# A change to a kernel

A Trainium2 kernel in raw Bass. Each change is traced through the code before it is run; then its result is given, and at the end why.

## The inputs

From the reference program:

~~~python
D_MODEL = 1024
BATCH = 1
SEQ = 256
DEPTH = 1
HEAD_DIM = 64
D_MIX = D_MODEL
MOBA_HEADS = (D_MIX // 2) // HEAD_DIM
NSA_HEADS = (D_MIX // 2) // HEAD_DIM
NSA_KV_GROUPS = 2
MOBA_BLOCK = 256
MOBA_TOPK = 3
MOBA_QCHUNK = 32
NSA_CMP_LEN = 32
NSA_CMP_STRIDE = 16
NSA_CMP_HIDDEN = 256
NSA_SLC_BLOCK = 64
NSA_SLC_TOPN = 16
NSA_WINDOW = 512
NSA_QCHUNK = 64
NSA_N_GATES = 3
REL_BUCKETS = 32
REL_MAX_EXACT = REL_BUCKETS // 2
REL_MAX_DIST = 128
N_BIAS_HEADS = MOBA_HEADS + NSA_HEADS
D_FF = 2816
RMS_EPS = 1e-6
PROJ_SIZES = (MOBA_HEADS * HEAD_DIM,) * 3 + (NSA_HEADS * HEAD_DIM,) + (NSA_KV_GROUPS * HEAD_DIM,) * 6 + (NSA_HEADS * NSA_N_GATES,)
D_IN_PROJ = sum(PROJ_SIZES)
PROJ_SPLITS = tuple(int(s) for s in np.cumsum(PROJ_SIZES)[:-1])
MIX_WIDTH = D_MODEL
PLE_DIM = 256
DA_WIDTH = MIX_WIDTH // 2
DA_HEADS = 4
DA_V_DIM = DA_WIDTH // DA_HEADS
DA_HEAD_DIM = DA_V_DIM // 2
ROT_DIM = DA_HEAD_DIM // 4
ROPE_THETA = 500000.0
Q_BLOCK = 128
HG_HEADS = 4
CHUNK = 64
def setup_inputs(seed=0):
    out = dict(first_inputs(seed))
    for name, value in second_inputs(seed + 1).items():
        if name != "x":
            out[name + "_2"] = value
    return out
def setup_inputs(seed=0):
    import zlib
    import numpy as np
    out = dict(_drawn_inputs(seed))
    spreads = {}
    factors = {'cmp_pos_k': 3.38,
     'lam_q1_2': 6.765,
     'lam_k1_2': 5.739,
     'lam_q2_2': 174.272,
     'hg_lb_gamma_2': 3.766,
     'hg_norm_g_2': 2.847,
     'ffn_conv_b_2': 6.377,
     'norm_ple_g_2': 21.254,
     'lam_k2_2': 64.0,
     'da_subln_g_2': 3.359,
     'norm_ffn_g_2': 2.862}
    for name, (base, spread) in spreads.items():
        noise = np.random.default_rng([zlib.crc32(name.encode()), seed]).standard_normal(out[name].shape)
        drawn = base * np.exp(spread * noise) if base else spread * noise
        out[name] = jnp.asarray(drawn.astype(out[name].dtype))
    for name, factor in factors.items():
        out[name] = (out[name] * factor).astype(out[name].dtype)
    return out
~~~

## The kernel

This version passes the check below. Parts that the changes do not touch are left out, as marked.

~~~python
import math
from contextlib import ExitStack
import numpy as np
import concourse.bass as bass
from concourse import mybir
F32 = mybir.dt.float32
F32R = mybir.dt.float32r
BF16 = mybir.dt.bfloat16
I32 = mybir.dt.int32
ALU = mybir.AluOpType
ACT = mybir.ActivationFunctionType
AX = mybir.AxisListType
P = 128
S = 256
# ... lines 15 to 19 left out
STEPS = DFF // HID
HD = 64
UNIT = 1024
RING = 6
# ... lines 24 to 26 left out
N_CMP = 15
# ... lines 28 to 43 left out
U_IN2 = U_FFN2 + 6 * STEPS
# ... lines 45 to 59 left out
INNER = 5
NBLK = P // 4
C_OUTER = C_LEVEL + INNER * NBLK
C_BUCKET = C_OUTER + 2 * P
REV = 384
# ... lines 65 to 73 left out
        same = (i[:, None] // (2 * h)) == (i[None, :] // (2 * h))
# ... lines 75 to 90 left out
def program(nc, t, out):
    ctx = ExitStack()
    with ctx:
# ... lines 94 to 96 left out
        def sem(name):
            if name not in sems:
                sems[name] = ctx.enter_context(nc.semaphore(name))
            return sems[name]
        raw = sb("w_raw", RING * UNIT)
        whi = sb("w_hi", RING * UNIT, F32R)
        wlo = sb("w_lo", RING * UNIT, F32R)
# ... lines 104 to 118 left out
        ARENA = 19800
        arena = sb("arena", ARENA)
        bank = [ctx.enter_context(nc.psum_tensor(f"bank{i}", [P, 512], F32)) for i in range(8)]
        def av(off, shape, p0=0, np_=P, tensor=arena, row=ARENA):
            n = 1
            for s_ in shape:
                n *= s_
            dims, step = [], n
            for s_ in shape:
                step //= s_
                dims.append([step, s_])
            return bass.AP(tensor=tensor[:].tensor, offset=p0 * row + off, ap=[[row, np_]] + dims)
        def raw_ap(tensor, row, off, dims, p0=0, np_=P):
            return bass.AP(tensor=tensor[:].tensor, offset=p0 * row + off, ap=[[row, np_]] + dims)
# ... lines 133 to 169 left out
        STG2 = a2.take(2 * 1024)
        HQ = a2.take(2 * 1024)
        HK = a2.take(2 * 1024)
        TA = a2.take(2 * 1024)
        TB = a2.take(1024)
        QT0 = a2.take(1024)
        AT = a2.take(2048)
# ... lines 177 to 179 left out
        DKT = a2.take(1024)
        DV = a2.take(1024)
        DE = a2.take(1024)
        DW = a2.take(512)
# ... lines 184 to 190 stand in the diff
                16: (sg, 2 * HID, 256), 32: (sg, 2 * HID, 384), 64: (sg, 2 * HID, 448)}
        lam_in = hb[:, 256:512]
        subln = hb[:, 768:896]
        posi = sb("posi", M, I32)
# ... lines 195 to 244 left out
        QUAD_SQ = ((cv[:, :], sg[:, :]), (av(DE, [512]), av(DE + 512, [512])))
        LEVELS_AT = {(4, 0): (0, 1), (4, 1): (2, 3), (4, 2): (4,), (4, 3): (5,), (5, 0): (6,), (5, 1): (7,),
                     (5, 2): (8,), (5, 3): (9,), (6, 0): (10, 11), (6, 1): (12, 13), (6, 2): (14, 15), (6, 3): (16, 17)}
        def both_ways(off, n, h):
            return raw_ap(arena, ARENA, off, [[2 * h, n // (2 * h)], [1024 + h, 2], [1, h]])
        def grown(base, pr, h):
            if h == 64:
                return raw_ap(arena, ARENA, base + pr * 512, [[1024 + h + P, 2], [S, 2], [1, h]])
            return raw_ap(arena, ARENA, base + pr * 512, [[1024 + h, 2], [2 * h, 256 // h], [1, h]])
        def growth(pr, h, keys):
# ... lines 255 to 257 left out
            if h == 64:
                return raw_ap(tensor, row, off + o + pr * 512 // h + 1, [[step + 2, 2], [4, 2], [0, h]])
            return raw_ap(tensor, row, off + o + pr * 512 // h + 1, [[step, 2], [2, 256 // h], [0, h]])
        def bias_of(h, n):
            return raw_ap(arena, ARENA, BIAS + h * S + n - 1, [[-1, n]])
# ... lines 263 to 270 left out
        row_loads.append((rows_b, 0, 66, t["ffn_conv_w_2"].rearrange("a j (k p) -> (a j k) p", p=P)))
        row_loads.append((rows_b, 66, 22, t["ffn_conv_b_2"].rearrange("a (k p) -> (a k) p", p=P)))
        ROW_LOADS = len(row_loads)
        def x_rows(c):
            m, n = divmod(c, 2)
# ... lines 276 to 287 stand in the diff
        OUT1_ORDER = ((0, 2), (0, 3), (0, 0), (1, 2), (1, 3), (1, 0), (0, 1), (1, 1))
        NX_BASE = {1: 0, 2: 4, 3: 8, 4: 16, 5: 20}
        block = ctx.enter_context(nc.Block())
        @block.sync
        def _(sp):
            def room(u):
                sp.wait_ge(*lo_ready(u - RING + 1))
            def dst(slot):
                return raw[:, slot * UNIT:(slot + 1) * UNIT]
# ... lines 297 to 310 left out
            def ffn(base, wg, wu, wd, first=False, ple=None):
                for j in range(4):
                    if base + j >= RING:
                        room(base + j)
                    load_gu((base + j) % RING, wg, wu, j, slice(0, HID))
# ... lines 316 to 319 left out
                last = base + 6 * STEPS - 2
                if ple is not None:
                    room(U_PLES[0])
                    load_down(U_PLES[0] % RING, ple, slice(0, P))
                    last = U_LAST3
                for b in range(2):
                    u = last + b
                    room(u)
                    load_down(u % RING, wd, slice((2 * STEPS - 2 + b) * P, (2 * STEPS - 1 + b) * P))
# ... lines 329 to 331 left out
            def step(base, wg, wu, wd, i, first=False):
                for j in range(6):
                    slot = (base + 4 + j) % RING
                    if not first or 4 + j >= RING:
                        sp.wait_ge(sem("lo_done"), i * 6 - lo_shift(base) + (base + 4 + j - 6 - RING + 1))
# ... lines 337 to 386 left out
        def _(pe):
# ... lines 388 to 393 left out
            def k_unit(slot, j, banks, w=512, at=None, tiles=range(M)):
                at = j if at is None else at
                wh = whi[:, slot * UNIT:(slot + 1) * UNIT].rearrange("p (k n) -> p k n", k=2)
                wl = wlo[:, slot * UNIT:(slot + 1) * UNIT].rearrange("p (k n) -> p k n", k=2)
                for m in tiles:
                    for kk in range(2):
                        k = 2 * at + kk
                        last = three(bank[banks[m]][:, 0:w], xT(xhi, k, m), xT(xlo, k, m),
                                     wh[:, kk, 0:w], wl[:, kk, 0:w], (j, kk) == (0, 0), (j, kk) == (3, 1))
                if M - 1 in tiles:
                    last.then_inc(sem("w_used"), 1)
# ... lines 405 to 427 left out
            def tile_passes(u, banks, w=512, ready=None, nrm=None, between=None):
                for m in range(M):
                    for j in range(4):
# ... lines 431 to 437 left out
                        for kk in range(2):
                            k = 2 * j + kk
                            last = three(bank[banks[m]][:, 0:w], xT(xhi, k, m), xT(xlo, k, m),
                                         wh[:, kk, 0:w], wl[:, kk, 0:w], (j, kk) == (0, 0), (j, kk) == (3, 1))
                        if m == M - 1:
                            last.then_inc(sem("w_used"), 1)
                        elif j == 3:
                            last.then_inc(sem("tile0_full"), 1)
# ... lines 446 to 485 left out
            def ffn(f, base):
# ... lines 487 to 504 left out
                def gate_up(i):
                    for j in range(4):
                        pe.wait_ge(sem("lo_done"), i * 6 - lo_shift(base) + (base + 4 + j - 6 + 1))
# ... lines 508 to 512 left out
                def down(i, first=False, last=False):
                    for b in range(2):
# ... lines 515 to 519 left out
                        pe.wait_ge(sem("lo_done"), i * 6 - lo_shift(base) + (base + 4 + 4 + b - 6 + 1))
# ... lines 521 to 559 left out
            def ffn_conv(base):
# ... lines 561 to 573 left out
                def gate_up(i):
                    for j in range(4):
                        pe.wait_ge(sem("lo_done"), i * 6 - lo_shift(base) + (base + 4 + j - 6 + 1))
# ... lines 577 to 579 left out
                def down(i, first=False):
                    for b in range(2):
                        if b == 0:
                            pe.wait_ge(sem("hlo_done"), i + n0)
                        pe.wait_ge(sem("lo_done"), i * 6 - lo_shift(base) + (base + 4 + 4 + b - 6 + 1))
# ... lines 585 to 670 left out
            for s_, base in ((0, U_CK), (1, U_CV)):
                pe.wait_ge(sem("z_done"), s_ + 1)
                for j in range(4):
                    u = base + j
                    pe.wait_ge(*lo_ready(u + 1))
                    for kk in range(4):
# ... lines 677 to 679 left out
                        last = three(bank[4 + s_][0:30, 0:256], hhi[:, zs], hlo[:, zs],
                                     whi[:, c:c + 256], wlo[:, c:c + 256], k == 0, k == 15)
                    last.then_inc(sem("w_used"), 1)
# ... lines 683 to 848 left out
            for s_ in range(24 + 2):
# ... lines 850 to 853 left out
                for i, m, at in OUT_AT:
                    if at == s_:
# ... lines 856 to 869 left out
            def tgroup2(g, p):
# ... lines 871 to 873 left out
                for q in range(2):
                    for m in range(M):
                        src = av(STG2 + STG2_AT[p] * 1024 + m * 512 + (2 * (g % 2) + q) * P, [P])
                        mm = pe.transpose(bank[2 + g % 2][:, q * S + m * P:q * S + (m + 1) * P], src, ident)
                mm.then_inc(sem("t2_full"), 1)
            def level(n):
                L, pr = divmod(n, 2)
                b = bank[4 + pr]
# ... lines 882 to 888 stand in the diff
                    pe.wait_ge(sem("hq_init"), 1)
                else:
                    pe.wait_ge(sem("grown_dve"), 2 * (L - 2) + pr + 1)
                if 1 <= L <= 7:
                    pe.wait_ge(sem("kmix_done"), n - 1)
                if L == 8:
                    pe.wait_ge(sem("grown_pool") if pr else sem("grown_k"), 7)
                if L == 1:
                    pe.wait_ge(sem("at0_done"), pr + 1)
                elif L >= 2:
                    pe.wait_ge(sem("at_done"), n - 3)
                for hh in range(2):
                    hd = 2 * pr + hh
                    for blk in range(2):
                        at = hd * S + blk * P
                        if L <= INNER:
# ... lines 905 to 916 stand in the diff
                            mm = pe.matmul(b[:, c:c + P], av(KMIX[pr] + hh * S + blk * P, [P]), both_ways(HQ + at, P, h),
                                           start=True, stop=True)
                            continue
                        if blk == 0:
                            k, q = av(HK + hd * S, [P]), av(HQ + 1024 + hd * S + P, [P])
                        else:
                            k, q = av(HK + 1024 + hd * S + P, [P]), av(HQ + hd * S, [P])
                        c = (2 * hh + blk) * P
                        mm = pe.matmul(b[:, c:c + P], k, q, start=True, stop=True)
                mm.then_inc(sem("lv_full"), 1)
# ... lines 927 to 937 left out
            def da_turn(h):
# ... lines 939 to 941 left out
                for k in range(2):
                    for m in range(M):
                        mm = pe.transpose(bank[2 + h % 2][:, k * S + m * P:k * S + (m + 1) * P],
                                          av(DW + m * S + k * P, [P]), ident)
                mm.then_inc(sem("dwt_full"), 1)
            def hg_out():
                pe.wait_ge(sem("at_done"), 14)
                pe.wait_ge(sem("at8_done"), 2)
                pe.wait_ge(sem("pk_done"), 14)
                for m in range(M):
                    for hd in range(4):
                        for k in range(2):
                            mm = pe.matmul(bank[4 + m][:, hd * P:(hd + 1) * P],
                                           av(AT + hd * 512 + k * S + m * P, [P]),
# ... lines 956 to 1041 left out
        def _(act):
            def split(v):
# ... lines 1044 to 1049 left out
                act.activation(whi[:, slot * UNIT:(slot + 1) * UNIT], raw[:, slot * UNIT:(slot + 1) * UNIT],
                               ACT.Copy).then_inc(sem("hi_done"), 1)
            def split_step(base, i, j):
# ... lines 1053 to 1056 left out
                act.activation(whi[:, slot * UNIT:(slot + 1) * UNIT], raw[:, slot * UNIT:(slot + 1) * UNIT],
                               ACT.Copy).then_inc(sem("hi_done"), 1)
            def norm_hi(n, chunks=range(4)):
                for c in chunks:
                    act.wait_ge(sem("xg_done"), 4 * n + c + 1)
                    act.activation(chunk_T(xhi, c), chunk_T(xg, c), ACT.Copy).then_inc(sem("xhi_done"), 1)
# ... lines 1063 to 1080 left out
            def ffn(f, base):
# ... lines 1082 to 1087 left out
                def h_hi(i):
                    act.wait_ge(sem("t_full"), i + n0)
                    act.activation(hhi[:, :], bank[6][:, :], ACT.Copy).then_inc(sem("hhi_done"), 1)
# ... lines 1091 to 1122 left out
            def ffn_conv(base):
# ... lines 1124 to 1138 left out
                def conv_hi(i):
# ... lines 1140 to 1142 left out
                    act.activation(hhi[:, :], cv[:, :], ACT.Copy).then_inc(sem("hhi_done"), 1)
# ... lines 1144 to 1152 left out
                act.activation(hb[:, 0:512], bank[0][:, :], ACT.Copy, scale=sm(RSTD)).then_inc(sem("h_done"), 1)
# ... lines 1154 to 1161 left out
                act.activation(chunk_T(xhi, 3), bank4(6), ACT.Copy).then_inc(sem("phi_done"), 1)
# ... lines 1163 to 1193 left out
            def staged(p, u_end):
# ... lines 1195 to 1198 left out
                if p == 0:
                    act.activation(av(VW, [P]), b[:, 128:256], ACT.Copy, scale=r)
                    act.activation(sm(GATES, 24), b[:, 256:280], ACT.Copy, scale=r).then_inc(sem("gates_raw"), 1)
                    act.activation(av(STG, [2, 2, HD]), dup(b, 0, 2), ACT.Copy, scale=r).then_inc(sem("pj_done"), 1)
                elif p == 1:
                    act.activation(av(VS, [P]), b[:, 384:512], ACT.Copy, scale=r)
                    act.activation(av(STG, [6, 2, HD]), dup(b, 0, 6), ACT.Copy, scale=r).then_inc(sem("pj_done"), 1)
                elif p == 7:
                    act.activation(av(VA, [512]), b[:, :], ACT.Copy, scale=r).then_inc(sem("pj_done"), 1)
                else:
                    act.activation(av(STG, [512]), b[:, :], ACT.Copy, scale=r).then_inc(sem("pj_done"), 1)
            for p, u in ((0, U_KW), (1, U_KC), (2, U_QB)):
                for j in range(3):
                    split(u + j + RING)
                    if p == 2 and j == 2:
                        act.wait_ge(sem("zf_done"), 2)
                        act.activation(hhi[:, 0:480], av(Z, [480]), ACT.Copy).then_inc(sem("zhi_done"), 1)
# ... lines 1216 to 1226 left out
            for s_, u in ((0, U_CK), (1, U_CV)):
                for j in range(4):
                    split(u + j + RING)
                if s_ == 0:
                    act.wait_ge(sem("zf_done"), 4)
                    act.wait_ge(sem("w_used"), U_CK + 4)
                    act.activation(hhi[:, 0:480], av(Z + 480, [480]), ACT.Copy).then_inc(sem("zhi_done"), 1)
# ... lines 1234 to 1256 left out
            def early_hi():
                act.wait_ge(sem("late_full"), 1)
                act.activation(hhi[:, :], bank[2][:, :], ACT.Copy).then_inc(sem("late_hi"), 1)
            def late_hi():
                act.wait_ge(sem("late_full"), 2)
                act.activation(xhi[:, 6 * S:8 * S], bank[2][:, :], ACT.Copy).then_inc(sem("late_hi"), 1)
            def pair_hi(k):
                act.wait_ge(sem("pair_full"), k + 1)
                act.activation(xhi[:, k * S:(k + 1) * S], bank[3][:, 0:S], ACT.Copy).then_inc(sem("pair_hi"), 1)
            def beside(s_):
                if s_ == 2:
                    act.wait_ge(sem("hidt_full"), 2)
                    for ht in range(2):
                        act.activation(av(HIDV + 120 * ht, [2, 4, N_CMP]),
                                       raw_ap(bank[3], 512, 30 * ht, [[N_CMP, 2], [0, 4], [1, N_CMP]]),
                                       ACT.Copy).then_inc(sem("hidv_done"), 1)
# ... lines 1273 to 1275 left out
                if s_ == 9:
                    act.wait_ge(sem("cmp_full"), 4)
                    act.activation(av(CET, [S], 0, 120), bank[2][0:120, 0:S], ACT.Copy).then_inc(sem("cet_done"), 1)
# ... lines 1279 to 1333 left out
            def sigmoids(g):
# ... lines 1335 to 1338 left out
                act.activation(av(HK + (0 if fwd else 1024) + (g % 2) * 512, [512]), bank[2 + g % 2][:, :],
                               ACT.Sigmoid, scale=-1.0).then_inc(sem(f"t2_done{g % 2}"), 1)
            def da_exp(h):
                for i in range(2):
# ... lines 1343 to 1345 left out
                    for m in range(M):
                        act.activation(av(DE + i * 512 + m * S, [S]), bank[6 + i][:, m * S:(m + 1) * S],
# ... lines 1348 to 1356 left out
            def weights_turned(h):
                act.wait_ge(sem("dwt_full"), h + 1)
                act.activation(av(DWT + 512 * h, [512]), bank[2 + h % 2][:, :], ACT.Copy).then_inc(sem("dwt_done"), 1)
            def ot_hi(i):
                act.wait_ge(sem("ot_full"), i + 1)
                act.activation(chunk_T(xhi, OT_CHUNKS[i]), bank4(OT_BANKS[i]), ACT.Copy).then_inc(sem("ohi_done"), 1)
            def turned2(g):
                act.wait_ge(sem("t2_full"), g + 1)
                o = {6: DQT, 7: DQT + 512, 8: DKT, 9: DKT + 512}[g]
                act.activation(av(o, [512]), bank[2 + g % 2][:, :], ACT.Copy).then_inc(sem(f"t2_done{g % 2}"), 1)
            def key_mix(n):
                L, pr = divmod(n, 2)
                if not 1 <= L <= 7:
                    return
                if L == 1:
                    act.wait_ge(sem("k_done"), 8)
                else:
                    act.wait_ge(sem("grown_pool") if pr else sem("grown_k"), L - 1)
                    act.wait_ge(sem("lv_full"), n - 1)
                h = 1 << (L - 1)
                act.activation(av(KMIX[pr], [256 // h, 2, h]), both_ways(HK + pr * 512, 512, h), ACT.Copy
                               ).then_inc(sem("kmix_done"), 1)
            def same_place(pr):
                act.wait_ge(sem("lv_full"), pr + 1)
                act.activation(av(ATN + pr * 4 * NBLK, [4 * NBLK]), bank[4 + pr][:, 0:4 * NBLK], ACT.Copy
# ... lines 1382 to 1392 stand in the diff
                               bank[4 + pr][:, :].rearrange("p (a b c) -> p a b c", a=2, b=2), ACT.Copy
                               ).then_inc(sem("at8_done"), 1)
            for p in range(8):
# ... lines 1396 to 1403 stand in the diff
                        staged2(p)
                    if k == 5:
                        quad_root(0)
                    if k == 6:
                        da_exp(3)
                        weights_turned(2)
                        continue
                    if k == 7:
                        continue
                    if (p, j) not in ((0, 0), (0, 1), (0, 2)):
                        split(U_IN2 + 4 * p + j + RING)
# ... lines 1415 to 1427 left out
                    if k == 3:
                        across(0)
                        across(1)
                    if k in (2, 4):
# ... lines 1432 to 1437 stand in the diff
                        quad_squares(0)
            for i in range(2):
                ot_hi(i)
            split(U_IN2 + 30 + RING)
            weights_turned(3)
            split(U_IN2 + 31 + RING)
# ... lines 1444 to 1473 left out
            def gate(n, m):
                act.activation(av(STG2 + 512 * (2 * n + m), [512]), bank[2 + 2 * n + m][:, :], ACT.Sigmoid,
# ... lines 1476 to 1505 left out
        def _(dve):
            def split(v):
# ... lines 1508 to 1510 left out
                dve.wait_ge(sem("hi_done"), v + 1)
                dve.tensor_tensor(wlo[:, s_], raw[:, s_], whi[:, s_].bitcast(F32), ALU.subtract
                                  ).then_inc(sem("lo_done"), 1)
            def split_step(base, i, j):
                v0 = base + 4 + j
                s_ = slice((v0 % RING) * UNIT, (v0 % RING + 1) * UNIT)
                dve.wait_ge(sem("hi_done"), i * 6 + (v0 + 1))
                dve.tensor_tensor(wlo[:, s_], raw[:, s_], whi[:, s_].bitcast(F32), ALU.subtract
                                  ).then_inc(sem("lo_done"), 1)
# ... lines 1520 to 1529 left out
            def rstd(n):
                dve.wait_ge(sem("ss_done"), 2 * n + 2)
                dve.tensor_scalar(sm(MS, 2), sm(SS, 2), 1.0 / D, EPS, ALU.mult, ALU.add).then_inc(sem("ms_done"), 1)
# ... lines 1533 to 1575 left out
            def ffn_conv(base):
                n0 = STEPS * 2
                def scaled_halves(i):
                    dve.wait_ge(sem("hlo_done"), i + n0)
                    dve.wait_ge(sem("w_used"), i * 6 + (base + 2))
                    for b in range(2):
                        dve.tensor_tensor(hb[:, b * 512:(b + 1) * 512].rearrange("p (k n) -> p k n", k=2),
                                          bank[b][:, :].rearrange("p (k n) -> p k n", k=2),
                                          raw_ap(arena, ARENA, ROW, [[0, 2], [1, S]]), ALU.mult).then_inc(sem("h_done"), 1)
# ... lines 1585 to 1690 left out
            def small_values():
                dve.tensor_tensor(mx, g0[:, :, 0, :], g0[:, :, 1, :], ALU.max).then_inc(sem("lbs"), 1)
                chain("lbs", 1)
                for l in range(2):
                    dve.tensor_tensor(tmp[:, :, l, :], g0[:, :, l, :], mx, ALU.subtract).then_inc(
# ... lines 1696 to 1700 left out
                dve.tensor_reduce(sm(LAMT, 2), l4[:, :, 0, :], AX.X, ALU.add).then_inc(sem("lamt"), 1)
            def angles():
# ... lines 1703 to 1710 left out
                dve.tensor_scalar(kk, ang, 1.0 / (2 * math.pi), ROUND, ALU.mult, ALU.add).then_inc(sem("trig"), 1)
                chain("trig", 3)
                dve.tensor_scalar(kk, kk, ROUND, None, ALU.subtract).then_inc(sem("trig"), 1)
                chain("trig", 4)
                for n, part in enumerate(TWO_PI):
                    dve.scalar_tensor_tensor(ang, kk, -part, ang, ALU.mult, ALU.add).then_inc(sem("trig"), 1)
                    chain("trig", 5 + n)
                dve.tensor_scalar(rc, ang, math.pi / 2, None, ALU.add).then_inc(sem("trig"), 1)
# ... lines 1719 to 1721 left out
                dve.tensor_tensor(rc, rc, gt, ALU.add).then_inc(sem("trig"), 1)
                chain("trig", 10)
                dve.tensor_scalar(sm(TRIG, 32), sm(TRIG, 32), PI_LOW, -PI_LOW, ALU.min, ALU.max).then_inc(sem("trig"), 1)
            def small_values_end():
# ... lines 1726 to 1734 left out
                dve.tensor_scalar(sm(OML, 8), sm(LB, 8), -1.0, 1.0, ALU.mult, ALU.add).then_inc(sem("lb_done"), 1)
                chain("exp_pre", 2)
                dve.tensor_tensor(sm(LAM), sm(LAMT + 1), sm(LAMT), ALU.subtract).then_inc(sem("lamt"), 1)
                chain("lamt", 3)
                dve.tensor_scalar(sm(LAM), sm(LAM), LAMBDA_INIT, None, ALU.subtract).then_inc(sem("lam_done"), 1)
# ... lines 1740 to 1764 left out
            def z(s_):
                dve.wait_ge(sem("tg_done"), 2 + s_)
                src = (KC, VC)[s_]
                for e in range(2):
                    i0 = raw_ap(arena, ARENA, src + e, [[2, 16], [S, 2], [16, N_CMP]], 64 * e, 64)
# ... lines 1770 to 1814 left out
            def cmp_softmax():
                dve.wait_ge(sem("cmp_full"), 3)
                dve.wait_ge(sem("bias_in"), 16 * BIAS_LOADS)
                for m, n in ((0, 7), (1, N_CMP)):
                    for e in range(2):
                        dve.tensor_tensor(raw_ap(arena, ARENA, CS + 120 * m + N_CMP * e, [[2 * N_CMP, 4], [1, n]]),
                                          raw_ap(bank[2 + e], 512, 60 * m, [[N_CMP, 4], [1, n]]),
                                          raw_ap(arena, ARENA, BIAS + (8 + e) * S + 96 + P * m, [[2 * S, 4], [-16, n]]),
                                          ALU.add).then_inc(sem("cs_raw"), 1)
# ... lines 1824 to 1828 left out
                dve.tensor_tensor(av(CS, [16, N_CMP]), av(CS, [16, N_CMP]),
                                  raw_ap(small, 512, CMX, [[1, 16], [0, N_CMP]]), ALU.subtract).then_inc(sem("cs_done"), 1)
            def cmp_weights():
                dve.wait_ge(sem("ce_done"), 1)
                dve.tensor_reduce(sm(CDEN, 16), av(CE, [16, N_CMP]), AX.X, ALU.add).then_inc(sem("cd"), 1)
# ... lines 1834 to 1848 left out
            def cmp_add():
                dve.wait_ge(sem("oc_done"), 2)
                dve.wait_ge(sem("o_done"), 10)
                for m in range(M):
                    o = xg[:, m * D + 512:m * D + 896]
                    dve.tensor_tensor(o, o, av(OC + 512 * m, [384]), ALU.add).then_inc(sem("oc_added"), 1)
# ... lines 1855 to 1878 left out
            def o_out(a):
# ... lines 1880 to 1888 left out
                elif a < 16:
# ... lines 1890 to 1894 left out
                    for m in range(M):
                        o = xg[:, m * D + 512 + h * HD:m * D + 512 + (h + 1) * HD]
                        more = o if which else av(OC + 512 * m + h * HD, [HD])
                        last = dve.scalar_tensor_tensor(o, b[:, REV + m * HD:REV + (m + 1) * HD],
                                                        sm(CF + 2 * a + m), more, ALU.mult, ALU.add)
                    last.then_inc(sem("o_done"), 1)
# ... lines 1901 to 2004 left out
            def staged2(p):
                if p in (3, 4, 5):
                    return
                dve.wait_ge(sem("w_used"), U_IN2 + 4 * p + 4)
# ... lines 2009 to 2013 left out
            def turned2(g):
                dve.wait_ge(sem("t2_full"), g + 1)
                dve.tensor_copy(av(QT0 + 512 * g, [512]), bank[2 + g % 2][:, :]).then_inc(sem(f"t2_done{g % 2}"), 1)
            def forget(g):
                z = 0 if g < 4 else 1
                dve.wait_ge(sem("sig_done"), g - 1)
                for q in range(2):
                    hd = 2 * (g % 2) + q
                    o = av(TA + (1024 if z == 0 else 0) + hd * S, [S])
                    dve.tensor_scalar(o, o, sm(OML + 4 * z + hd), sm(LB + 4 * z + hd), ALU.mult, ALU.add
                                      ).then_inc(sem("f_done"), 1)
            def hg_prepare():
# ... lines 2026 to 2028 left out
                dve.tensor_tensor(av(HQ, [2, 1024]), av(TA, [2, 1024]), raw_ap(arena, ARENA, QT0, [[0, 2], [1, 1024]]),
# ... lines 2030 to 2041 left out
            def level(n):
                L, pr = divmod(n, 2)
                if not 1 <= L <= 7:
                    return
                h = 1 << (L - 1)
                if n == 2:
                    dve.wait_ge(sem("con3_in"), 16)
                dve.wait_ge(sem("lv_full"), n + 1)
                if L >= 2:
                    dve.wait_ge(sem("grown_dve"), 2 * (L - 2) + pr + 1)
                dve.tensor_tensor(grown(HQ, pr, h), grown(HQ, pr, h), growth(pr, h, False), ALU.mult
                                  ).then_inc(sem("grown_dve"), 1)
# ... lines 2054 to 2060 stand in the diff
                    dve.copy_predicated(av(ATN + pr * 4 * NBLK, [4, NBLK]),
                                        raw_ap(con, C_ALL, C_LEVEL + (L - 1) * NBLK, [[0, 4], [1, NBLK]]).bitcast(I32),
                                        bank[4 + pr][:, 0:4 * NBLK].rearrange("p (a c) -> p a c", a=4)
                                        ).then_inc(sem("at_done"), 1)
                    return
                dve.copy_predicated(raw_ap(arena, ARENA, AT + pr * 1024, [[512, 2], [384, 2], [1, P]]),
# ... lines 2067 to 2072 stand in the diff
                    return
                h = 1 << (L - 1)
# ... lines 2075 to 2081 stand in the diff
                dve.tensor_tensor(grown(HK, 0, h), grown(HK, 0, h), growth(0, h, True), ALU.mult
                                  ).then_inc(sem("grown_k"), 1)
            def da_max(h):
                for i in range(2):
                    dve.wait_ge(sem("ds_full"), 2 * h + i + 1)
# ... lines 2087 to 2089 left out
            def da_weights(h):
# ... lines 2091 to 2098 left out
                for m in range(M):
                    dve.scalar_tensor_tensor(av(DW + m * S, [S]), av(DE + 512 + m * S, [S]), sm(DRC + 4 * h + 2 + m),
                                             av(DE + m * S, [S]), ALU.mult, ALU.add).then_inc(sem("dw_done"), 1)
# ... lines 2102 to 2105 left out
            def quad_sums(k):
                for m in range(M):
                    dve.wait_ge(sem("sq_done"), 2 * k + m + 1)
                    dve.tensor_reduce(sm(QSS + 8 * k + 4 * m, 4), QUAD_SQ[k][m].rearrange("p (h d) -> p h d", h=4),
                                      AX.X, ALU.add).then_inc(sem("qss_done"), 1)
                dve.wait_ge(sem("qss_done"), 2 * k + 2)
                if k:
                    dve.wait_ge(sem("deps_done"), 1)
                    dve.scalar_tensor_tensor(sm(QMS + 8, 8), sm(QSS + 8, 8), 1.0 / P, sm(DEPS, 8), ALU.mult, ALU.add
                                             ).then_inc(sem("qms_done"), 1)
                else:
                    dve.tensor_scalar(sm(QMS, 8), sm(QSS, 8), 1.0 / P, EPS, ALU.mult, ALU.add
# ... lines 2118 to 2141 left out
            def ot_lo(i):
                dve.wait_ge(sem("ohi_done"), i + 1)
                c = OT_CHUNKS[i]
                dve.tensor_tensor(chunk_T(xlo, c), bank4(OT_BANKS[i]), chunk_T(xhi, c).bitcast(F32), ALU.subtract
# ... lines 2146 to 2148 left out
            for p in range(8):
                for j in range(4):
                    k = 4 * (p - 6) + j
                    levels = LEVELS_AT.get((p, j), ())
                    if (p, j) == (4, 1):
                        levels = ()
                    if k in (1, 2):
                        for n in levels:
                            grow_keys(n)
                        for n in levels:
                            level(n)
                        levels = ()
                    if k == 3:
                        staged2(6)
                        split(U_IN2 + 26 + RING)
# ... lines 2164 to 2166 left out
                    if k == 5:
                        quad_sums(0)
                        continue
                    if k == 6:
                        quad_scale(0)
                        da_max(3)
                        quad_gain(0)
                        continue
                    if j == 3 and p != 6:
                        staged2(p)
# ... lines 2177 to 2187 stand in the diff
                        g = T2_AT[p, j][0]
                        turned2(g) if p == 1 else forget(g)
# ... lines 2190 to 2202 stand in the diff
                split(U_IN2 + j + RING)
            quad_sums(1)
            quad_scale(1)
            quad_gain(1)
            for j in range(2):
# ... lines 2208 to 2242 left out
            def gated(n, m):
# ... lines 2244 to 2247 left out
                dve.tensor_tensor(x_chunk(2 * m + n), x_chunk(2 * m + n), g, ALU.add).then_inc(sem("nx_ready"), 1)
            def last_mean(m):
                dve.wait_ge(sem("ss_last"), 3 + m)
                dve.tensor_tensor(sm(SS + m), sm(SQ + 2 * m), sm(SQ + 2 * m + 1), ALU.add).then_inc(sem("ms_sum"), 1)
                dve.wait_ge(sem("ms_sum"), m + 1)
                dve.tensor_scalar(sm(MS + m), sm(SS + m), 1.0 / D, EPS, ALU.mult, ALU.add).then_inc(sem("ms_done"), 1)
# ... lines 2254 to 2271 left out
        def _(pool):
# ... lines 2273 to 2307 left out
            for u in range(PL0, PL1):
                c = slice((u % RING) * UNIT, (u % RING + 1) * UNIT)
                pool.wait_ge(sem("hi_done"), u + 1)
                pool.tensor_tensor(wlo[:, c], raw[:, c], whi[:, c].bitcast(F32), ALU.subtract
                                   ).then_inc(sem("lo_pool"), 1)
# ... lines 2313 to 2315 left out
            for z in range(2):
                for g in range(2):
                    pool.wait_ge(sem(f"t2_done{g}"), 2 + z)
                    for q in range(2):
                        hd = 2 * g + q
# ... lines 2321 to 2327 stand in the diff
                pool.wait_ge(sem("pk_done"), 2 * (p + 1))
                x1, x2 = (raw_ap(arena, ARENA, base + o, [[512, 2], [HD, 8], [1, 8]]) for o in (0, 8))
                c, s_ = (raw_ap(small, 512, o, [[8, 2], [0, 8], [1, 8]]) for o in (COS, SIN))
                r = [av(ROT + 128 * i, [2, 8, 8]) for i in range(4)]
                if n:
                    pool.wait_ge(sem("rot_done"), 6 * n)
                for i, (a_, b_) in enumerate(((x1, c), (x2, s_), (x2, c), (x1, s_))):
                    pool.tensor_tensor(r[i], a_, b_, ALU.mult).then_inc(sem("rot_done"), 1)
                pool.wait_ge(sem("rot_done"), 6 * n + 4)
                pool.tensor_tensor(x1, r[0], r[1], ALU.subtract).then_inc(sem("rot_done"), 1)
                pool.tensor_tensor(x2, r[2], r[3], ALU.add).then_inc(sem("rot_done"), 1)
            def grow(L):
                h = 1 << (L - 1)
# ... lines 2341 to 2352 stand in the diff
                grow(L)
            pool.wait_ge(sem("vec_in"), 32)
            for m in range(M):
                pool.wait_ge(sem("pk_done"), 11 + m)
                o = av(HGS + 512 * m, [4, P])
                pool.tensor_tensor(o, o, raw_ap(hb, 1024, 896, [[0, 4], [1, P]]), ALU.mult).then_inc(sem("hgs_done"), 1)
            lo(4)
            for m in range(M):
                pool.dma_start(av(PIN + m * 256, [256]), t["p_2"][0, 0, m * P:(m + 1) * P, :]).then_inc(sem("p_in"), 16)
# ... lines 2362 to 2387 left out
~~~

## The check

Each version is built for the chip and then run in the instruction-level simulator with its race detector on. The run must end, and the outputs must be finite and agree with the reference within bounds. A version can fail by a data race, a semaphore race, a deadlock, NaN or inf, wrong values, a read of memory that it has not written, or a refusal by the build. The simulator fills memory that was never written with NaN and refuses most reads of bytes that still belong to an earlier tile.

## Change 1, to the kernel above

~~~diff
--- before.py
+++ after.py
@@ -184,7 +184,7 @@
         ATN = a2.take(8 * NBLK)
         DWT = TA
         KMIX = (DV, DV + 512)
-        KSUM, ROT, PIN = DE, DW, STG2
+        ROT, PIN = DW, STG2
         ROW = QT0
         PLE_BANK = {(0, 0): 0, (1, 0): 1, (0, 1): 6, (1, 1): 7}
         T_AT = {1: (arena, ARENA, TA), 2: (arena, ARENA, TB), 4: (cv, 2 * S, 0), 8: (sg, 2 * HID, 0),
@@ -276,12 +276,15 @@
             return t["x"][0, m * P:(m + 1) * P, n * 512:(n + 1) * 512]
         TILE0_FFN, TILE0_OUT, TILE0_GATE = (1, 3, 6), {U_OUT2: 5}, (7, 8)
         PL0, PL1 = U_QA[1] + RING, U_OUT1 + 6
+        POOLED = tuple(range(PL0, PL1)) + (U_IN2 + 20, U_IN2 + 21)
+        def pooled(u):
+            return sum(w < u for w in POOLED)
         def lo_ready(u):
-            if PL0 < u <= PL1:
-                return sem("lo_pool"), u - PL0
-            return sem("lo_done"), u if u <= PL0 else u - (PL1 - PL0)
+            if u - 1 in POOLED:
+                return sem("lo_pool"), pooled(u)
+            return sem("lo_done"), u - pooled(u)
         def lo_shift(base):
-            return PL1 - PL0 if base >= PL1 else 0
+            return pooled(base)
         FILL_AT = (0, 1, 2, 3, 4, 4, 5, 6, 7, 8, 9, 9, 10, 11, 12, 13, 14, 14, 15, 16, 16, 17)
         OUT_AT = ((0, 0, 18), (0, 1, 19), (1, 0, 20), (1, 1, 21), (3, 0, 22), (4, 0, 23), (2, 0, 24), (2, 1, 24))
         OUT1_BANK = {(0, 0): 0, (0, 1): 1, (1, 0): 2, (1, 1): 5}
@@ -882,7 +885,7 @@
                 if L == 0:
                     if pr == 0:
                         pe.wait_ge(sem("pk_done"), 8)
-                    pe.wait_ge(sem("ksum_done"), 1)
+                    pe.wait_ge(sem("k_done"), 8)
                     pe.wait_ge(sem("t2_done0"), 1)
                     pe.wait_ge(sem("t2_done1"), 1)
                 elif L == 1:
@@ -905,12 +908,17 @@
                             c = (2 * hh + blk) * NBLK
                             for j in range(4):
                                 a_, i0 = at + j * NBLK, j * NBLK
+                                o = b[i0:i0 + NBLK, c:c + NBLK]
                                 if L == 0:
-                                    k, q = av(KSUM + a_, [NBLK]), av(QT0 + a_, [NBLK])
+                                    pe.matmul(o, av(HK + a_, [NBLK]), av(QT0 + a_, [NBLK]), start=True, stop=False)
                                 else:
-                                    k = av(KMIX[pr] + hh * S + blk * P + i0, [NBLK])
-                                    q = both_ways(HQ + a_, NBLK, 1 << (L - 1))
-                                mm = pe.matmul(b[i0:i0 + NBLK, c:c + NBLK], k, q, start=True, stop=True)
+                                    mm = pe.matmul(o, av(KMIX[pr] + hh * S + blk * P + i0, [NBLK]),
+                                                   both_ways(HQ + a_, NBLK, 1 << (L - 1)), start=True, stop=True)
+                            if L == 0:
+                                for j in range(4):
+                                    a_, i0 = at + j * NBLK, j * NBLK
+                                    mm = pe.matmul(b[i0:i0 + NBLK, c:c + NBLK], av(HK + 1024 + a_, [NBLK]),
+                                                   av(QT0 + a_, [NBLK]), start=False, stop=True)
                             continue
                         if 1 <= L <= 7:
                             h, c = 1 << (L - 1), (2 * hh + blk) * P
@@ -1382,11 +1390,11 @@
                                ).then_inc(sem("at0_done"), 1)
             def spread():
                 act.wait_ge(sem("at_done"), 2 * INNER)
-                for j in range(4):
+                for j in range(2):
                     last = act.activation(raw_ap(arena, ARENA, AT + j * NBLK, [[512, 4], [384, 2], [1, NBLK]],
                                                  j * NBLK, NBLK),
                                           av(ATN, [4, 2, NBLK], j * NBLK, NBLK), ACT.Copy)
-                last.then_inc(sem("at0_done"), 1)
+                last.then_inc(sem("at_spread"), 1)
             def across(pr):
                 act.wait_ge(sem("lv_full"), 17 + pr)
                 act.activation(raw_ap(arena, ARENA, AT + pr * 1024 + P, [[512, 2], [P, 2], [1, P]]),
@@ -1396,8 +1404,6 @@
                 for j in range(4):
                     k = 4 * (p - 6) + j
                     if k in (1, 2):
-                        if k == 1:
-                            spread()
                         for n in LEVELS_AT[p, j]:
                             key_mix(n + 2)
                     if j == 3 and p != 6:
@@ -1432,6 +1438,8 @@
                         weights_turned(k // 2 - 1)
                     if k == 2:
                         staged2(6)
+                    if k == 0:
+                        spread()
                     if k in (0, 2, 4):
                         da_exp(k // 2)
                     if k == 4:
@@ -2054,7 +2062,7 @@
                 if L == 1:
                     dve.wait_ge(sem("at0_done"), pr + 1)
                 elif L == INNER + 1:
-                    dve.wait_ge(sem("at0_done"), 3)
+                    dve.wait_ge(sem("at_spread"), 3)
                 else:
                     dve.wait_ge(sem("at_done"), n - 3)
                 if L <= INNER:
@@ -2067,6 +2075,12 @@
                                     raw_ap(con, C_ALL, C_OUTER + (L - INNER - 1) * P, [[0, 2], [0, 2], [1, P]]).bitcast(I32),
                                     bank[4 + pr][:, :].rearrange("p (a b c) -> p a b c", a=2, b=2)
                                     ).then_inc(sem("at_done"), 1)
+            def spread():
+                dve.wait_ge(sem("at_done"), 2 * INNER)
+                for j in range(2, 4):
+                    dve.tensor_copy(raw_ap(arena, ARENA, AT + j * NBLK, [[512, 4], [384, 2], [1, NBLK]],
+                                           j * NBLK, NBLK),
+                                    av(ATN, [4, 2, NBLK], j * NBLK, NBLK)).then_inc(sem("at_spread"), 1)
             def grow_keys(n):
                 L = n // 2
                 if n % 2 or not 1 <= L <= 7:
@@ -2075,7 +2089,7 @@
                 if L == 1:
                     dve.wait_ge(sem("hq_init"), 1)
                     dve.wait_ge(sem("t_prod"), 6)
-                    dve.wait_ge(sem("ksum_done"), 1)
+                    dve.wait_ge(sem("lv_full"), 1)
                 else:
                     dve.wait_ge(sem("grown_k"), L - 1)
                 dve.wait_ge(sem("kmix_done"), n - 1)
@@ -2177,11 +2191,21 @@
                     if k == 7:
                         da_weights(3)
                         continue
-                    for n in levels:
-                        grow_keys(n)
+                    if (p, j) != (4, 2):
+                        for n in levels:
+                            grow_keys(n)
                     if k == 2:
                         da_max(1)
                         continue
+                    if (p, j) == (3, 2):
+                        level(2)
+                        level(3)
+                        grow_keys(4)
+                        continue
+                    if (p, j) == (3, 3):
+                        continue
+                    for n in levels:
+                        level(n)
                     if (p, j) not in ((0, 0), (0, 1)):
                         split(U_IN2 + 4 * p + j + RING)
                     if p < 4 and (p, j) in T2_AT:
@@ -2190,13 +2214,10 @@
                     if (p, j) == (3, 1):
                         hg_prepare()
                         grow_keys(2)
-                    if (p, j) == (3, 2):
-                        level(2)
-                        level(3)
-                    for n in levels:
-                        level(n)
                     if k in (0, 4):
                         da_max(k // 2)
+                    if k == 0:
+                        spread()
             for i in range(2):
                 ot_lo(i)
             for j in (29, 30, 31):
@@ -2321,7 +2342,11 @@
                         o = av(HK + z * 1024 + hd * S, [S])
                         pool.tensor_scalar(o, o, sm(OML + 4 * z + hd), None, ALU.mult).then_inc(sem("k_done"), 1)
             pool.wait_ge(sem("k_done"), 8)
-            pool.tensor_tensor(av(KSUM, [1024]), av(HK, [1024]), av(HK + 1024, [1024]), ALU.add).then_inc(sem("ksum_done"), 1)
+            def pool_split(u):
+                c = slice((u % RING) * UNIT, (u % RING + 1) * UNIT)
+                pool.wait_ge(sem("hi_done"), u + 1)
+                pool.tensor_tensor(wlo[:, c], raw[:, c], whi[:, c].bitcast(F32), ALU.subtract
+                                   ).then_inc(sem("lo_pool"), 1)
             def rotate(n, p):
                 base = STG2 + 1024 * STG2_AT[p]
                 pool.wait_ge(sem("trig_done"), 2)
@@ -2341,12 +2366,15 @@
                 pool.wait_ge(sem("kmix_done"), 2 * L)
                 if L == 1:
                     pool.wait_ge(sem("t_prod"), 6)
+                    pool.wait_ge(sem("lv_full"), 2)
                 else:
                     pool.wait_ge(sem("grown_pool"), L - 1)
                 pool.tensor_tensor(grown(HK, 1, h), grown(HK, 1, h), growth(1, h, True), ALU.mult
                                    ).then_inc(sem("grown_pool"), 1)
+            for u in POOLED[-2:]:
+                pool_split(u)
+            grow(1)
             rotate(0, 3)
-            grow(1)
             grow(2)
             rotate(1, 4)
             for L in range(3, 8):
~~~

### Trace

1. Hunks in order.
 - KSUM (on DE) is dropped.
 - `POOLED`, `pooled(u)`, `lo_ready` and `lo_shift` now also cover units U_IN2+20 and U_IN2+21.
 - PE level 0 becomes two accumulated matmuls in bank 4+pr and waits `k_done` 8.
 - ACT `spread` does j=0,1, increments `at_spread`, and moves from (6,1) to (6,0), ahead of `da_exp(0)`.
 - DVE `level` waits `at_spread` 3. A DVE `spread` covers j=2,3.
 - `grow_keys` at L=1 waits `lv_full` 1.
 - The DVE loop skips splits at (3,2) and (3,3), runs levels before the split, and moves `grow_keys(4)` to (3,2).
 - Pool loses the KSUM add, gains two splits, waits `lv_full` 2 in `grow(1)`, and runs `grow(1)` before `rotate(0, 3)`.

2. Level 0 accumulation. Does a later `start=True` erase an open sum? For hh=0, blk=0, c=0, four `start=True, stop=False` matmuls write partitions 0-31, 32-63, 64-95 and 96-127, columns 0-31. Four `start=False` matmuls then hit the same places. The Trainium skill's PSUM page says a first matmul clears bits over the bank times the quadrants it writes, and each of these four writes only its own quadrant. The next c (32, 64, 96) starts after the former pair has closed, and clearing leaves data alone. Each sum is HK forward·Q plus HK backward·Q, which equals the old (HK+HK')·Q. The final `mm` is the last accumulating matmul, so `lv_full` follows all eight. The values hold.

3. Operands of level 0. HK is written by ACT and scaled in place by Pool, with `k_done` counting z, g, q: 2·2·2 = 8. PE waits `k_done` 8, so both halves (HK and HK+1024) are final. QT0 is covered by the kept `t2_done0/1` waits.

4. PE now reads HK itself, where it used to read their sum in KSUM. Can the in-place growth overwrite it early?
 - pr=0 reads hd 0 and 1, offsets 0..511 and 1024..1535. `grown(HK, 0, h)` touches the same halves, and `dve.wait_ge(sem("lv_full"), 1)` orders it after level n=0.
 - pr=1 reads 512..1023 and 1536..2047. Pool `grow(1)` touches those and has `pool.wait_ge(sem("lv_full"), 2)`.
 - Both growths also keep `kmix_done` against the ACT read.
 Both overwrites are therefore ordered.

5. Counts of split units. Let N = PL1−PL0. For the old Pool units, `pooled(u)` = u−PL0, as before. Unit 20 (relative to U_IN2) is ready at `lo_pool` N+1, and unit 21 at N+2. For unit 22, `lo_ready(U_IN2+23)` gives U_IN2+23−N−2. DVE has skipped exactly N+2 by then. Skips: 4p+j+6=20 is (3,2), 21 is (3,3); both hit `continue` before the split. (4,0) splits 22. Later FFN bases shift by N+2. U_FFN2 is below U_IN2, so its shift takes neither new unit. Pool emits 20 and 21 in order after the PL units.

6. Is the wlo slot free when Pool writes it? `pool.wait_ge(sem("hi_done"), u + 1)` is the same guard as DVE `split`. The earlier Pool loop uses the same code. ACT's waits inside split are left out, but the guard value is in unit order and equals the one DVE relied upon for these very units. Reload of the raw slots goes through `room`, which now names `lo_pool` for unit 26 (`lo_ready(U_IN2+21)`).

7. Do the `continue` lines drop other work? (3,3) formerly reached `staged2(3)`, which comes earlier and returns for 3. T2_AT is not printed. `hg_prepare` at (3,1) reads TA, which `forget` finishes, so a forget at (3,2) would have come too late in the passing code. Groups 6 to 9 are turned by ACT. No lost work is shown.

8. Deadlock around (3,1) and (3,2). DVE at (3,1) has split 19 before `grow_keys(2)` waits for `lv_full` 1. PE reaches level 0 at about (4,0), needing units up to 16 or so, all split. It also needs `pk_done` 8 from ACT at (3,3), whose split of 21 needs raw unit 21, so lo of unit 15, already done.
 At (3,2), `level(2)` needs `lv_full` 3. `grow_keys(4)` needs `kmix_done` 3, hence `key_mix(4)`, which waits `grown_k` 1 and `lv_full` 3; both are earlier. ACT may advance through splits 22 and 23 meanwhile, with raw room from lo of 16 and 17. For raw room, even split 25 needs only lo of 19. PE's unit 20 comes from Pool. No cycle appears.

9. Pool reorder. `pool_split` of 21 needs ACT's split at (3,3). `grow(1)` needs `kmix_done` 2 and `lv_full` 2, then `rotate(0, 3)` follows. Could PE need that rotation before level 1? Group 6 uses p=3 output, staged only at the end of (3,3), and level (0,1) sits at (4,0). The PE ordering lines for group 6 are left out; no printed line puts the group before level 1.

10. The spread. Levels n=2..11 give `at_done` 10. DVE runs `level(10)`, `level(11)`, `da_max(0)`, then its spread at (6,0); ACT waits `at_done` 10 before `da_exp(0)`. PE level 11 needs `kmix_done` 10 and `at_done` 8, and neither comes from ACT's later `da_exp(0)`. ACT adds 1 and DVE adds 2 to `at_spread`, total 3, and the only wait takes the total. ACT increments on its second copy only; that engine is described as strict FIFO and the old code used the same last-copy signal.

11. DVE spread shapes. Partitions 64-95 and 96-127, input [4,2,32] of ATN (256 wide), output steps 512, 384, 1: columns j·32 and 384+j·32 of each head block. That matches the ACT form for those j. One SBUF input, fp32, is legal. The off-diagonal part (128..383) written by `across` is disjoint. `level(12)` waits for all of it, and `hg_out` follows through `at_done` 14. AT is now written somewhat sooner, and earlier users of those bytes are not printed.

12. Levels before splits. At (4,2), `level(4)` waits `lv_full` 5, and PE there needs units 18 and 19 at most; split 24 can follow. At (5,0), `grow_keys(6)` needs `kmix_done` 5, from `key_mix(6)`, which needs `grown_k` 2 (done at (3,2)) and `lv_full` 5. At (6,0), split 30 follows level 11, and unit 30 is used at (7,2). The orders close. `grow_keys(4)` is skipped at (4,2), so it runs once.

13. Weighing. No certain fault was found. The riskiest new access is level 0 reading HK directly while Pool and DVE grow it in place; the `lv_full` 1 and 2 waits close it. The residual risk is a cycle or reuse through unprinted scheduling lines. The forecast is that the version should pass.

Verdict before the run: it passes the check (chance of passing: 77 in 100).

### Result

The version passed the check.

## Why change 1 passed

A near version failed with a data race:

~~~text
RaceCondition: Serialization hazard (Pool instruction with Q7 core 2 reading SBUF partitions 32-47 then Pool instruction with Q7 core 0 reading SBUF partitions 32-47): the earlier instruction is Pool instruction #95 and engine Pool is only synchronized with Pool instructions through #94 when the current instruction issues; two Q7 cores both reading, or both writing, the same 16 SBUF partitions at the same time can corrupt data and hang the Pool engine (seen on trn2 hardware). Make the Pool engine wait for the earlier instruction's completion before it issues the current one.
Earlier instruction:
[cut]
~~~

From that version to this one (the hunks that bear on the fault; 2 others are left out):

~~~diff
--- before.py
+++ after.py
@@ -1389,4 +1389,11 @@
                 act.activation(av(ATN + pr * 4 * NBLK, [4 * NBLK]), bank[4 + pr][:, 0:4 * NBLK], ACT.Copy
                                ).then_inc(sem("at0_done"), 1)
+            def spread():
+                act.wait_ge(sem("at_done"), 2 * INNER)
+                for j in range(2):
+                    last = act.activation(raw_ap(arena, ARENA, AT + j * NBLK, [[512, 4], [384, 2], [1, NBLK]],
+                                                 j * NBLK, NBLK),
+                                          av(ATN, [4, 2, NBLK], j * NBLK, NBLK), ACT.Copy)
+                last.then_inc(sem("at_spread"), 1)
             def across(pr):
                 act.wait_ge(sem("lv_full"), 17 + pr)
@@ -2054,5 +2063,5 @@
                     dve.wait_ge(sem("at0_done"), pr + 1)
                 elif L == INNER + 1:
-                    dve.wait_ge(sem("at_spread"), 1)
+                    dve.wait_ge(sem("at_spread"), 3)
                 else:
                     dve.wait_ge(sem("at_done"), n - 3)
@@ -2067,4 +2076,10 @@
                                     bank[4 + pr][:, :].rearrange("p (a b c) -> p a b c", a=2, b=2)
                                     ).then_inc(sem("at_done"), 1)
+            def spread():
+                dve.wait_ge(sem("at_done"), 2 * INNER)
+                for j in range(2, 4):
+                    dve.tensor_copy(raw_ap(arena, ARENA, AT + j * NBLK, [[512, 4], [384, 2], [1, NBLK]],
+                                           j * NBLK, NBLK),
+                                    av(ATN, [4, 2, NBLK], j * NBLK, NBLK)).then_inc(sem("at_spread"), 1)
             def grow_keys(n):
                 L = n // 2
@@ -2331,11 +2348,4 @@
                 pool.tensor_tensor(wlo[:, c], raw[:, c], whi[:, c].bitcast(F32), ALU.subtract
                                    ).then_inc(sem("lo_pool"), 1)
-            def spread():
-                pool.wait_ge(sem("at_done"), 2 * INNER)
-                for j in range(4):
-                    last = pool.tensor_copy(raw_ap(arena, ARENA, AT + j * NBLK, [[512, 4], [384, 2], [1, NBLK]],
-                                                   j * NBLK, NBLK),
-                                            av(ATN, [4, 2, NBLK], j * NBLK, NBLK))
-                last.then_inc(sem("at_spread"), 1)
             def rotate(n, p):
                 base = STG2 + 1024 * STG2_AT[p]
@@ -2369,6 +2379,4 @@
             rotate(1, 4)
             for L in range(3, 8):
-                if L == 7:
-                    spread()
                 grow(L)
             pool.wait_ge(sem("vec_in"), 32)
~~~

The easiest place to break was the engine that moves the diagonal blocks. The near version ran them on Pool as four `pool.tensor_copy` calls over `NBLK` = 32 partitions, starting at 0, 32, 64 and 96. Pool cores are counted from the operand's start partition, so the copy at j=1 gives partitions 32-47 to core 0. A full-height Pool instruction gives them to core 2. That is the message's pair: core 2, then core 0, on 32-47.

The message does not name #95. It is likely `grow(6)`: the copies were issued when `L == 7`, before `grow(7)` reached `pool.wait_ge(sem("grown_pool"), L - 1)`, and of Pool's own increments `grow(6)` had waited for `grown_pool` 5, beside ACT's `kmix_done` 12, which fits "through #94". The only wait in `spread`, `at_done` 10, concerns DVE results. In the printed lines its latest tie to Pool runs through `key_mix(11)`, which waits `grown_pool` 4, so it does not cover `grow(6)`.

Here j=0,1 are `act.activation` and j=2,3 are `dve.tensor_copy`, so no Q7 core takes part. The Pool work that this change adds or moves, `pool_split`, `grow` and `rotate`, starts at partition 0, so each core keeps its own 16 partitions. `dve.wait_ge(sem("at_spread"), 3)` collects one ACT and two DVE increments. The deciding rule, two Q7 cores both reading, or both writing, the same 16 partitions, comes from the message.

The trace in hindsight. The forecast was right. Steps 10 and 11 cover the moved copies: `at_spread` totals 1 + 2 = 3, and the shapes match. The trace never asked which Q7 core reads which partitions, neither for the copies nor for the new Pool splits, and that is the hazard the near run shows; its named risk, growth of HK in place, is a different one and is closed by the `lv_full` 1 and 2 waits.

Step 6's "same guard as DVE `split`" rests on left-out lines, since the start of that function is not printed. Steps 7, 8 and 9 lean on the unprinted `T2_AT` and PE schedule. For this build, the pass settles the open doubts about deadlock and reuse of AT in the simulator; the chip was not run.

To carry over. When copies at start partitions 32, 64 or 96 are placed on or taken off Pool, count the Q7 cores from each operand's start and look for a wait or an explicit drain that covers any earlier Pool instruction in which a different core reads the same 16 partitions that the copy reads, or writes the same 16 that it writes.
